# A change to a kernel

A Trainium2 kernel in Tile for eight cores. Each change is traced through the code before it is run; then its result is given, and at the end why.

## The inputs

From the reference program:

~~~python
D_MODEL = 1024
BATCH = 1
SEQ = 512
DEPTH = 2
N_MIXERS = 2
N_A_LAYERS = (DEPTH + 1) // 2
N_B_LAYERS = DEPTH // 2
SSM_GROUP = 16
SSM_GROUPS = D_MODEL // SSM_GROUP
SSM_STATE = 64
N_DIR = 2
DT_MIN = 1e-3
DT_MAX = 1e-1
CONV_WIDTH = 3
MEM_LEN = 256
XATTN_HEADS = 4
XATTN_HEAD_DIM = D_MODEL // XATTN_HEADS
D_FF = 4 * D_MODEL
EPS = 1e-6
kernel_name = "hybrid_s5_shortconv_encoder"
~~~

The reference program's inputs, by name, type and shape, before any split over the cores:

~~~text
x: bfloat16 [1, 512, 1024]
mem: bfloat16 [1, 256, 1024]
norm_mix: bfloat16 [2, 1024]
norm_xattn: bfloat16 [2, 1024]
norm_mem: bfloat16 [2, 1024]
norm_ffn: bfloat16 [2, 1024]
norm_final: bfloat16 [1024]
a_w_in: bfloat16 [1, 1024, 1024]
a_lambda_re: bfloat16 [1, 2, 64, 64]
a_lambda_im: bfloat16 [1, 2, 64, 64]
a_log_dt: bfloat16 [1, 2, 64]
a_b_re: bfloat16 [1, 2, 64, 64, 16]
a_b_im: bfloat16 [1, 2, 64, 64, 16]
a_c_re: bfloat16 [1, 2, 64, 16, 64]
a_c_im: bfloat16 [1, 2, 64, 16, 64]
a_d: bfloat16 [1, 64, 16]
a_w_glu: bfloat16 [1, 1024, 1024]
a_w_out: bfloat16 [1, 1024, 1024]
b_w_in: bfloat16 [1, 1024, 3072]
b_conv_w: bfloat16 [1, 3, 1024]
b_w_out: bfloat16 [1, 1024, 1024]
x_w_q: bfloat16 [2, 1024, 1024]
x_w_kv: bfloat16 [2, 1024, 2048]
x_w_o: bfloat16 [2, 1024, 1024]
f_w1: bfloat16 [2, 1024, 4096]
f_w2: bfloat16 [2, 4096, 1024]
~~~

## The kernel

This version passes the check below. Parts that the changes do not touch are left out, as marked.

~~~python
import math
from concourse import mybir
from concourse import masks
F32, BF16, F16 = mybir.dt.float32, mybir.dt.bfloat16, mybir.dt.float16
AF = mybir.ActivationFunctionType
OP = mybir.AluOpType
AX = mybir.AxisListType
ALL = ("core_a", "core_b", "hbm")
GROUPS = [list(range(8))]
EPS = 1e-6
MAGIC = 12582912.0
TWO_PI = 6.283185
HALF = 256
def input_shard_spec():
    col = (None, None, ALL)
    ssm = (None, None, ALL, None)
    ssm5 = (None, None, ALL, None, None)
    return {
        "x": col, "a_w_in": col, "a_w_glu": col, "a_w_out": col, "b_w_out": col,
        "x_w_o": col, "f_w1": col, "f_w2": (None, ALL, None),
        "x_w_q": (None, None, ("core_a", "core_b")),
        "a_lambda_re": ssm, "a_lambda_im": ssm, "a_log_dt": col,
# ... lines 23 to 27 left out
def kernel(tc, ins, outs):
# ... lines 29 to 34 left out
    with ExitStack() as st:
        cst = st.enter_context(tc.sbuf_pool(name="cst", bufs=1))
        wp = st.enter_context(tc.sbuf_pool(name="wp", bufs=1))
        wk = st.enter_context(tc.sbuf_pool(name="wk", bufs=2))
# ... lines 39 to 41 left out
        s5 = s5_scope.__enter__()
        def mm(shape=None, dt=F32):
            return pp.tile(shape or [128, 512], dt, name="mm", tag="mm", bufs=4)
        def mk(shape=None, dt=F32):
            return pp.tile(shape or [128, 512], dt, name="mk", tag="mk", bufs=1)
        def tr(shape, dt):
            return pp.tile(shape, dt, name="tr", tag="tr", bufs=2)
        def sm(shape, dt=F32):
            return pp.tile(shape, dt, name="sm", tag="sm", bufs=1)
        dma = nc.sync.dma_start
        V, S, G, T = nc.vector, nc.scalar, nc.gpsimd, nc.tensor
        gate = []
        def later(inst):
            for g in gate:
                tc.add_manual_dep(inst.ins, g.ins.name, mybir.DependencyInfo(
                    mybir.DependencyClass.Sync, mybir.DependencyReason.DATA), reason="load behind the exchange")
        def wload(name, src, n, parts=1, which=None, t=None):
            t = t or wp.tile([128, src.shape[0] // 128, n], BF16, name=name)
            v = src.rearrange("(k p) n -> p k n", p=128)
            kk = src.shape[0] // 128 // parts
            for i in which or range(parts):
                later(dma(out=t[:, i * kk:(i + 1) * kk], in_=v[:, i * kk:(i + 1) * kk]))
            return t
        PRE = S.preload_act_table_set
        PRE("natural_log_exp_and_others")
        xs = s5.tile([128, 4, 128], BF16, name="xs")
        gt = cst.tile([128, 128], BF16, name="gt")
        gt2 = cst.tile([128, 128], BF16, name="gt2")
        ldt = cst.tile([128, 2], BF16, name="ldt")
        V.memset(gt[:], 0.0)
        V.memset(gt2[:], 0.0)
        S.dma_start(out=xs[:], in_=ins["x"][0].rearrange("(b p) f -> p b f", p=128))
# ... lines 74 to 79 left out
        br = s5.tile([128, 8, 16], BF16, name="br")
        bi = s5.tile([128, 8, 16], BF16, name="bi")
        cr0 = s5.tile([128, 2, 64], BF16, name="cr0")
        ci0 = s5.tile([128, 2, 64], BF16, name="ci0")
# ... lines 84 to 88 left out
        db = s5.tile([128, 8, 16], BF16, name="db")
# ... lines 90 to 95 left out
        mem = cst.tile([128, 2, 1024], BF16, name="mem")
        w_k, w_v, w_q, w_o, w_1, w_2 = [], [], [], [], [], []
        def load_kv(i):
            w_k.append(wload(f"w_k{i}", ins["x_w_kv"][i][:, bass.ds(head * 256, 256)], 256))
            w_v.append(wload(f"w_v{i}", ins["x_w_kv"][i][:, bass.ds(head * 256 + 1024, 256)], 256))
        def load_layer(i):
            load_qo(i)
            load_1(i)
            load_2(i)
        def load_qo(i):
            w_q.append(wload(f"w_q{i}", ins["x_w_q"][i], 256))
            w_o.append(wload(f"w_o{i}", ins["x_w_o"][i], 128))
        def load_1(i):
            w_1.append(wload(f"w_1{i}", ins["f_w1"][i], 512, 2))
        def load_2(i):
            w_2.append(wload(f"w_2{i}", ins["f_w2"][i], 1024, 2))
        def warm(n):
            ps = mk()
            for _ in range(n):
                T.matmul(ps[:], idh[:], Zf[:, 0:512], start=True, stop=True)
        ET = mybir.EngineType
        order = tc.manual_schedule(engines={ET.PE, ET.Activation, ET.DVE})
        order.__enter__()
        idf = cst.tile([128, 128], F32, name="idf")
        masks.make_identity(nc, idf[:])
        idb = cst.tile([128, 128], BF16, name="idb")
        V.tensor_copy(idb[:], idf[:])
        idh = cst.tile([128, 128], F16, name="idh")
        V.tensor_copy(idh[:], idf[:])
        oneb = cst.tile([128, 1], BF16, name="oneb")
        V.memset(oneb[:], 1.0)
        epst = cst.tile([128, 1], F32, name="epst")
        V.memset(epst[:], EPS)
        halfpi = cst.tile([128, 1], F32, name="halfpi")
        V.memset(halfpi[:], math.pi / 2)
        ln16 = cst.tile([128, 1], F32, name="ln16")
        V.memset(ln16[:], -math.log(16.0))
        E = s5.tile([128, 18], F32, name="E")
# ... lines 134 to 139 left out
        K64 = s5.tile([128, 64], F32, name="K64")
        G.iota(K64[:], [[1, 64]], base=0, **io)
        Z = s5.tile([128, 8, 240], F16, name="Z")
        V.memset(Z[:], 0.0)
        SH = s5.tile([128, 352], F16, name="SH")
        G.memset(SH[:], 0.0)
        V.tensor_copy(SH[:, 112:240], idh[:])
        Zf = cst.tile([128, 512], F16, name="Zf")
        G.memset(Zf[:], 1.0)
        V.tensor_copy(Z[:, :, 112:128], idh[:].rearrange("p (g h) -> p g h", g=8))
        sent = []
        def allgather(stream, src, dst, pattern):
            with tc.collective(replica_groups=GROUPS, shared_outs=[dst], sems=1, stream=stream) as cc:
                (recv,) = cc.sems
                inc = cc.remote_dma_broadcast_einops(dst, src, remote_sem=recv, repeat=pattern)
                sent.append(cc.last_trigger)
                cc.wait_inc(recv, inc, acquire=[dst])
        def alltoall(stream, src, dst, pattern):
            with tc.collective(replica_groups=GROUPS, shared_outs=[dst], sems=1, stream=stream) as cc:
                (recv,) = cc.sems
                inc = cc.remote_dma_broadcast_einops(dst, src, remote_sem=recv, rearrange=pattern)
                sent.append(cc.last_trigger)
                cc.wait_inc(recv, inc, acquire=[dst])
        def norm_part(half, h, g, tag=""):
            w = h.shape[-1]
            pay = ex.tile([128, w // 2 + w // 128], F32, name=f"pay{half}{tag}", tag=f"pay{half}{tag}", bufs=1 if tag else None)
            sq = wk.tile([128, HALF], BF16, name="sq", tag="sq")
            S.activation(sq[:, 0:w], h, AF.Square)
            V.tensor_scalar(pay[:, 0:w // 2].bitcast(F16), h, g, None, op0=OP.mult)
            return pay, sq, w, tag
        def norm_send(half, part):
            pay, sq, w, tag = part
            nb = w // 128
            ps = sm([128, nb])
            for b in range(nb):
                T.matmul(ps[:, b:b + 1], sq[:, b * 128:(b + 1) * 128], oneb[:], start=True, stop=True)
            (S.copy if tag else V.tensor_copy)(pay[:, w // 2:], ps[:])
            ev = (e2 if tag else ex).tile([128, 8, w // 2 + nb], F32, name=f"ev{half}{tag}", tag=f"ev{half}{tag}", bufs=1)
            allgather(f"s{2 if tag == 'b' else half}", pay[:], ev[:], "R p f -> S p R f")
            return ev
        def send_norm(half, h, g):
            return norm_send(half, norm_part(half, h, g))
        def stats(ssv, nb, *powers, bias=0.0):
            t = wk.tile([128, nb], F32, name="sst", tag="sst", bufs=4)
            V.tensor_reduce(t[:], ssv.rearrange("p r b -> p b r"), axis=AX.X, op=OP.add)
            S.activation(t[:], t[:], AF.Ln, scale=1.0 / 1024, bias=epst[:])
            rs = []
            for power in powers:
                r = wk.tile([128, nb], F32, name="rst", tag="rst", bufs=6)
                S.activation(r[:], t[:], AF.Exp, scale=power, bias=bias)
                rs.append(r)
            return rs if len(rs) > 1 else rs[0]
        def rows(r, nb, name, ps=None):
            ps = tr([128, nb, 128], F32) if ps is None else ps
            for b in range(nb):
                T.transpose(ps[:, b, :], r[:, b:b + 1].to_broadcast([128, 128]), idf[:])
            t = wk.tile([128, HALF], F32, name=name, tag=name)[:, 0:nb * 128]
            S.activation(t, ps[:].rearrange("p b t -> p (b t)"), AF.Copy)
            return t
        def gathered(ps, w, rhs, n=8, col=slice(0, 128)):
            for k in range(n):
                T.matmul(ps, w[:, k, col], rhs(k), start=(k == 0), stop=(k == n - 1))
        def gains(src, name, alloc=None):
            gps = (alloc or tr)([128, 128], BF16)
            T.transpose(gps[:], src[:], idb[:])
            t = cst.tile([128, 128], F32, name=name)
            V.tensor_copy(t[:], gps[:])
            return t
        xps = tr([128, 4, 128], BF16)
        for b in range(4):
            T.transpose(xps[:, b, :], xs[:, b, :], idb[:])
        V.tensor_copy(gt[64:72, :].rearrange("g (r p) -> g r p", r=2), ldt[64:72, :].unsqueeze(2).to_broadcast([8, 2, 64]))
        gc0 = gains(gt, "gc0")
        h = [cst.tile([128, HALF], F32, name=f"h{c}") for c in range(2)]
        g_mix = [gc0[:, 32:33], gc0[:, 33:34]]
        evx = []
        xsq = wk.tile([128, 128], BF16, name="xsq", tag="xsq")
        for c in range(2):
            pay = ex.tile([128, HALF // 2 + 2], F32, name=f"pay{c}", tag=f"pay{c}")
            for b in range(2):
                S.activation(xsq[:], xs[:, 2 * c + b, :], AF.Square, accum_out=pay[:, HALF // 2 + b:HALF // 2 + b + 1])
            evx.append(pay)
        for c in range(2):
            pay = evx[c]
            S.activation(pay[:, 0:HALF // 2].bitcast(F16), xps[:, 2 * c:2 * c + 2, :].rearrange("p b t -> p (b t)"), AF.Copy, scale=g_mix[0])
            ev = ex.tile([128, 8, HALF // 2 + 2], F32, name=f"ev{c}", tag=f"ev{c}", bufs=1)
            allgather(f"s{c}", pay[:], ev[:], "R p f -> S p R f")
            evx[c] = ev
        gate[:] = sent[-2:]
        later(dma(out=mem[:], in_=ins["mem"][0].rearrange("(b p) f -> p b f", p=128)))
        load_kv(0)
        w_glu = wload("w_glu", ins["a_w_glu"][0], 128)
# ... lines 232 to 234 left out
        b_in = wp.tile([128, 3, 8, 128], BF16, name="b_in")
        b_out = None
        def b_in_load(s_):
            later(dma(out=b_in[:, s_], in_=ins["b_w_in"][0][:, bass.ds(pid * 128 + s_ * 1024, 128)].rearrange("(k p) n -> p k n", p=128)))
        lre, lim = gc0[:, 0:8], gc0[:, 8:16]
        sc = lambda n, w: s5.tile([128, 8, w], F32, name=n)
        s8 = lambda n: s5.tile([128, 8], F32, name=n)
        dt = s5.tile([128, 8], F32, name="dt")
# ... lines 243 to 250 left out
        alp = s5.tile([128, 8], F32, name="alp")
        tau = s5.tile([128, 8], F32, name="tau")
# ... lines 253 to 256 left out
        ang = s5.tile([128, 8, 18], F32, name="ang")
        rnd = s5.tile([128, 8, 18], F32, name="rnd")
        V.tensor_tensor(ang[:], Eb, tau[:].unsqueeze(2).to_broadcast([128, 8, 18]), op=OP.mult)
        V.tensor_tensor(mag[:], Eb, alp[:].unsqueeze(2).to_broadcast([128, 8, 18]), op=OP.mult)
        V.tensor_scalar(rnd[:], ang[:], MAGIC, MAGIC, op0=OP.add, op1=OP.subtract)
        V.tensor_tensor(ang[:], ang[:], rnd[:], op=OP.subtract)
        S.activation(mag[:], mag[:], AF.Exp)
        cps = tr([128, 2, 128], BF16)
        T.transpose(cps[:, 0, :], cr0[:].rearrange("q r p -> q (r p)"), idb[:])
        T.transpose(cps[:, 1, :], ci0[:].rearrange("q r p -> q (r p)"), idb[:])
        Cre = s5.tile([128, 8, 16], F16, name="Cre")
        nCim = s5.tile([128, 8, 16], F16, name="nCim")
        PRE("trig_and_small")
        sinp, cosp = sc("sinp", 18), sc("cosp", 18)
        S.activation(sinp[:], ang[:], AF.Sin, scale=TWO_PI)
        aang = s5.tile([128, 8, 18], F32, name="aang")
        S.activation(aang[:], ang[:], AF.Abs)
        S.activation(cosp[:], aang[:], AF.Sin, scale=-TWO_PI, bias=halfpi[:])
        rot = s5.tile([128, 8, 64], F32, name="rot")
        rrd = s5.tile([128, 8, 64], F32, name="rrd")
        V.tensor_tensor(rot[:], K64[:].unsqueeze(1).to_broadcast([128, 8, 64]), ang[:, :, 17:18].to_broadcast([128, 8, 64]), op=OP.mult)
        V.tensor_scalar(rrd[:], rot[:], MAGIC, MAGIC, op0=OP.add, op1=OP.subtract)
        V.tensor_tensor(rot[:], rot[:], rrd[:], op=OP.subtract)
        sinr = s5.tile([128, 8, 64], F16, name="sinr")
        cosr = s5.tile([128, 8, 64], F16, name="cosr")
        S.activation(sinr[:], rot[:], AF.Sin, scale=TWO_PI)
        arot = rrd
        S.activation(arot[:], rot[:], AF.Abs)
        S.activation(cosr[:], arot[:], AF.Sin, scale=-TWO_PI, bias=halfpi[:])
        PRE("natural_log_exp_and_others")
        CZ = s5.tile([128, 2, 2, 8, 16], F16, name="CZ")
        G.memset(CZ[:], 0.0)
        S.activation(Cre[:], cps[:, 0, :].rearrange("q (g h) -> q g h", g=8), AF.Copy)
        S.activation(nCim[:], cps[:, 1, :].rearrange("q (g h) -> q g h", g=8), AF.Copy, scale=-1.0)
        are, aim = [s5.tile([128, 8, 16], F16, name=n) for n in ("are", "aim")]
        ar1, ai1 = s5.tile([128, 8], F32, name="ar1"), s5.tile([128, 8], F32, name="ai1")
        V.tensor_tensor(ai1[:], mag[:, :, 16], sinp[:, :, 16], op=OP.mult)
        V.tensor_tensor(aim[:], mag[:, :, 0:16], sinp[:, :, 0:16], op=OP.mult)
        V.tensor_tensor(ar1[:], mag[:, :, 16], cosp[:, :, 16], op=OP.mult)
        V.tensor_tensor(are[:], mag[:, :, 0:16], cosp[:, :, 0:16], op=OP.mult)
        a1i = ai1[:]
        V.tensor_scalar(am1[:], ar1[:], -1.0, None, op0=OP.add)
# ... lines 299 to 307 left out
        def cmul(eng, o_re, o_im, xr, xi, yr, yi, shape, tag, neg=False, mid=None):
            t = []
            for n in range(2):
                big = s5.tile([128, 2, 6 if len(shape) == 4 else 8] + shape[2:], F16, name=f"{tag}{n}", tag=f"{tag}{n}", bufs=1)[:, :, 0:shape[1]]
                t += [big[:, 0], big[:, 1]]
            eng.tensor_tensor(t[0], xr, yr, op=OP.mult)
            eng.tensor_tensor(t[1], xi, yi, op=OP.mult)
            eng.tensor_tensor(o_re, t[0], t[1], op=OP.add if neg else OP.subtract)
            if mid:
                mid()
            eng.tensor_tensor(t[2], xr, yi, op=OP.mult)
            eng.tensor_tensor(t[3], xi, yr, op=OP.mult)
            return eng.tensor_tensor(o_im, t[2], t[3], op=OP.subtract if neg else OP.add)
        Bre = s5.tile([128, 8, 16], F16, name="Bre")
        Bim = s5.tile([128, 8, 16], F16, name="Bim")
        q3 = lambda t: t[:].unsqueeze(2).to_broadcast([128, 8, 16])
        rs = [stats(evx[c][:, :, HALF // 2:], 2, -0.5) for c in range(2)]
        cmul(V, Bre[:], Bim[:], q3(qre), q3(qim), br[:], bi[:], [128, 8, 16], "rq")
        dec = s5.tile([128, 8, 64], F32, name="dec")
        G.tensor_copy(dec[:], mag[:, :, 17:18].to_broadcast([128, 8, 64]))
        G.memset(dec[:, :, 0:1], 0.0)
        psu = []
        for c in range(2):
            ps = mm()
            gathered(ps[:, 0:HALF], w_in, lambda k: evx[c][:, k, 0:HALF // 2].bitcast(F16))
            psu.append(ps)
        rx = [rows(rs[c], 2, "rb") for c in range(2)]
        mss = cst.tile([128, 2], F32, name="mss")
        msq = wk.tile([128, 1024], BF16, name="msq", tag="mh", bufs=1)
        def mem_sq(b):
            S.activation(msq[:], mem[:, b, :], AF.Square, accum_out=mss[:, b:b + 1])
        usb = s5.tile([128, 8, 64], F16, name="usb")
        def put_u():
            for c in range(2):
                V.tensor_tensor(usb[:, :, c * 32:(c + 1) * 32].rearrange("p j k -> p k j"),
                                psu[c][:, 0:HALF].rearrange("p (k j) -> p k j", j=8),
                                rx[c][:].rearrange("p (k j) -> p k j", j=8), op=OP.mult)
        sh4 = [128, 8, 8, 16]
        pw = lambda t, o, gs: t[:, :, o:o + 8].unsqueeze(3).to_broadcast(sh4)[:, gs]
        vec = lambda t, gs: t[:].unsqueeze(2).to_broadcast(sh4)[:, gs]
        WTre = s5.tile(sh4, F16, name="WTre")
        WTim = s5.tile(sh4, F16, name="WTim")
        Cr = s5.tile(sh4, F16, name="Cr")
        nCi = s5.tile(sh4, F16, name="nCi")
        def cpart(gs):
            cmul(G, Cr[:, gs], nCi[:, gs], pw(are, 8, gs), pw(aim, 8, gs), vec(Cre, gs), vec(nCim, gs),
                 [128, gs.stop - gs.start, 8, 16], "pt", neg=True)
        for eng, tag, gs in ((G, "pt", slice(6, 8)), (V, "rv", slice(0, 6))):
            last = cmul(eng, WTre[:, gs], WTim[:, gs], pw(are, 0, gs), pw(aim, 0, gs), vec(Bre, gs), vec(Bim, gs),
                 [128, gs.stop - gs.start, 8, 16], tag, mid=put_u if eng is V else None)
            if eng is G:
                last_g = last
        dg = s5.tile([128, 8, 16], BF16, name="dg")
        with tc.issue_after(last_g.ins):
            G.tensor_tensor(dg[:], db[:], idf[:, 112:128].unsqueeze(1).to_broadcast([128, 8, 16]), op=OP.mult)
            for n, t in enumerate((Cre, nCim)):
                G.tensor_copy(CZ[0:64, 0, n], t[0:64])
                G.tensor_copy(CZ[64:128, 1, n], t[64:128])
        cpart(slice(0, 4))
        cpart(slice(4, 8))
        Win = []
        def win(t):
            o = s5.tile([128, 8, 128], F16, name=f"Win{len(Win)}")
            ps = mm([128, 8, 128], F16)
            for g in range(8):
                T.transpose(ps[:, g, :], t[:, g].rearrange("p j h -> p (j h)"), idh[:])
            S.activation(o[:], ps[:], AF.Copy)
            Win.append(o)
        win(WTre)
        psU = mm([128, 8, 64])
        for g in range(8):
            for j in range(8):
                T.matmul(psU[:, g, :], Z[:, g, (7 - j) * 16:(7 - j) * 16 + 128], usb[:, j, :], start=(j == 0), stop=(j == 7))
        U = s5.tile([128, 8, 64], F16, name="U")
        V.tensor_copy(U[:], psU[:])
        mem_sq(0)
        mem_sq(1)
        rm = cst.tile([128, 2], F32, name="rm")
        S.activation(rm[:], mss[:], AF.Ln, scale=1.0 / 1024, bias=epst[:])
        S.activation(rm[:], rm[:], AF.Exp, scale=-0.5)
        win(WTim)
        gc = gains(gt2, "gc", mk)
        memT = cst.tile([128, 8, 256], BF16, name="memT")
        memps = []
        for k2, al in enumerate((mk, mm)):
            ps = al([128, 4, 256], BF16)
            for k in range(4):
                for b in range(2):
                    T.transpose(ps[:, k, b * 128:(b + 1) * 128], mem[:, b, (k2 * 4 + k) * 128:(k2 * 4 + k + 1) * 128], idb[:])
            memps.append(ps)
        def mem_evac(k2):
            V.tensor_copy(memT[:, k2 * 4:(k2 + 1) * 4, :], memps[k2][:])
        mem_evac(0)
        mem_evac(1)
        w16 = []
        for n in range(2):
            ps = mm([128, 8, 64])
            for g in range(8):
                T.matmul(ps[0:64, g, 1:64], Win[n][:, g, 0:64], U[:, g, 0:63], start=True, stop=True)
                T.matmul(ps[64:128, g, 1:64], Win[n][:, g, 64:128], U[:, g, 63:0:-1], start=True, stop=True)
            o = s5.tile([128, 8, 64], F16, name=f"w16{n}")
            G.memset(o[:, :, 0:1], 0.0)
            (V.tensor_copy if n else S.copy)(o[:, :, 1:64], ps[:, :, 1:64])
            w16.append(o)
        psF = mm([128, 2, 8, 16])
        T.matmul(psF[:, 0], idb[:], dg[:], start=True, stop=False)
        for r in range(2):
            for g in range(8):
# ... lines 416 to 419 left out
        Fs = s5.tile([128, 2, 8, 16], F16, name="Fs")
        S.activation(Fs[:], psF[:], AF.Copy)
        s3 = [128, 8, 64]
        ta = lambda n, dt_=F16: s5.tile(s3, dt_, name=n, tag=n, bufs=1)
# ... lines 424 to 434 left out
        V.tensor_tensor_scan(f2(hr), f2(dec), f2(wr), 0.0, op0=OP.mult, op1=OP.add)
        V.tensor_tensor_scan(f2(hi_), f2(dec), f2(wi), 0.0, op0=OP.mult, op1=OP.add)
        sr, si = ta("sr"), ta("si")
        q1, q2, q3_, q4 = ta("p1"), ta("p2"), ta("p3"), ta("p4")
        for gs in (slice(0, 4), slice(4, 8)):
# ... lines 440 to 450 left out
        mh = ml = None
        def gained(i, ks, low=False):
            for k in ks:
                S.activation(mh[:, k, :], memT[:, k, :], AF.Copy, scale=g_mem[i][:, k:k + 1])
                if low:
                    lows(i, (k,))
        def lows(i, ks):
            for k in ks:
                V.scalar_tensor_tensor(ml[:, k, :], memT[:, k, :], g_mem[i][:, k:k + 1], mh[:, k, :], op0=OP.mult, op1=OP.subtract)
        def new_gained():
            nonlocal mh, ml
            mh = wk.tile([128, 8, 256], F16, name="mh", tag="mh", bufs=1)
            ml = wk.tile([128, 8, 256], F16, name="ml", tag="ml", bufs=1)
        kv = [tuple(cst.tile([128, 2, 256], F16, name=f"{n}{i}") for n in ("kh", "kl", "vv")) for i in range(2)]
        kps, vps = {}, {}
        def k_mm(i, d, low):
            if not low:
                kps[d] = (mk if d == 0 else tr)([128, 256], F32)
            for k in range(8):
                T.matmul(kps[d][:], w_k[i][:, k, d * 128:(d + 1) * 128], (ml if low else mh)[:, k, :],
                         start=(k == 0 and not low), stop=(k == 7 and low))
        def k_out(i, d):
            kh, kl, vv = kv[i]
            kf = wk.tile([128, 256], F32, name="kf", tag="kf")
            V.tensor_tensor(kf[:], kps[d][:], rmb[:], op=OP.mult)
            S.activation(kh[:, d, :], kf[:], AF.Copy)
            G.tensor_tensor(kl[:, d, :], kf[:], kh[:, d, :], op=OP.subtract)
        def v_mm(i, b, ks=range(8)):
            if ks[0] == 0:
                vps[b] = (mm if i == 0 else mk)([128, 256])
            for k in ks:
                T.matmul(vps[b][:], mh[:, k, b * 128:(b + 1) * 128], w_v[i][:, k, :], start=(k == 0), stop=(k == 7))
        def v_out(i, b):
            S.activation(kv[i][2][:, b, :], vps[b][:], AF.Copy, scale=rm[:, b:b + 1])
        new_gained()
        gained(0, range(3))
        M = s5.tile([128, 8, 128], F16, name="M")
        for j4 in range(2):
            ps = mm([128, 4, 8, 16])
            for jj in range(4):
                j = j4 * 4 + jj
                T.matmul(ps[:, jj], SH[:, 112 + (7 - j) * 16:240 + (7 - j) * 16], Fs[:, 0], start=True, stop=False)
                T.matmul(ps[:, jj], SH[:, 112 - j * 16:240 - j * 16], Fs[:, 1], start=False, stop=True)
            S.activation(M[:].rearrange("p g (j h) -> p j g h", j=8)[:, j4 * 4:(j4 + 1) * 4], ps[:], AF.Copy)
        gained(0, range(3, 8))
        rmb = rows(rm, 2, "rmb")
        k_mm(0, 0, False)
        k_mm(0, 1, False)
        zT = s5.tile([64, 8, 8, 16], F16, name="zT")
# ... lines 500 to 512 left out
        for c in range(2):
            t = cst.tile([128, HALF], F16, name=f"z{c}")
            V.tensor_copy(t[:].rearrange("p (k j) -> p j k", j=8), zps[:, :, c * 32:(c + 1) * 32])
            z.append(t)
            e = ex.tile([128, 8, HALF], F16, name=f"eg{c}", tag=f"eg{c}")
            allgather(f"s{c}", t[:], e[:], "R p f -> S p R f")
            evz.append(e)
        v_mm(0, 0)
        v_mm(0, 1)
        lows(0, range(4, 8))
        k_mm(0, 0, True)
        v_out(0, 0)
        v_out(0, 1)
        dgf = cst.tile([128, 128], BF16, name="dgf")
        S.activation(dgf[:], idf[:], AF.Copy, scale=g_fin)
        hf = [cst.tile([128, HALF], F16, name=f"hf{c}") for c in range(2)]
        dgw = cst.tile([128, 3, 128], BF16, name="dgw")
# ... lines 530 to 534 left out
        for c in range(2):
            ps = mm()
            gathered(ps[:, 0:HALF], w_glu, lambda k: evz[c][:, k, :])
            th = wk.tile([128, HALF], F16, name="th", tag="th")
            S.activation(th[:], ps[:, 0:HALF], AF.Tanh, scale=0.5)
            z2 = ex.tile([128, HALF], F16, name=f"z2{c}", tag=f"pl{c}")
            V.scalar_tensor_tensor(z2[:], th[:], 1.0, z[c][:], op0=OP.add, op1=OP.mult)
            e = ex.tile([128, 8, HALF], F16, name=f"eg{c}", tag=f"eg{c}")
            allgather(f"s{c}", z2[:], e[:], "R p f -> S p R f")
            evg.append(e)
        PRE("natural_log_exp_and_others")
        k_mm(0, 1, True)
        k_out(0, 0)
        k_out(0, 1)
        new_gained()
        gained(1, range(3))
        s5_scope.__exit__(None, None, None)
        wp = st.enter_context(tc.sbuf_pool(name="wp1", bufs=1, reuse_waits="tile"))
        e2 = st.enter_context(tc.sbuf_pool(name="e2", bufs=1, reuse_waits="tile"))
        def xattn_send(i, c, fill=None):
            sq = wk.tile([128, HALF], BF16, name="sq", tag="sq")
            S.activation(sq[:], h[c][:], AF.Square)
            fill() if fill else warm(3)
            ps = sm([128, 2])
            for b in range(2):
                T.matmul(ps[:, b:b + 1], sq[:, b * 128:(b + 1) * 128], oneb[:], start=True, stop=True)
            pay = e2.tile([128, 2, 128], F16, name=f"qp{c}", tag=f"qp{c}")
            V.tensor_scalar(pay[:], h[c][:].rearrange("p (e t) -> p e t", e=2), g_xat[i], None, op0=OP.mult)
            rep = e2.tile([128, 4, 2, 65], F32, name=f"qr{c}", tag=f"qr{c}", bufs=1)
            V.tensor_copy(rep[:, :, :, 0:64], pay[:].bitcast(F32).unsqueeze(1).to_broadcast([128, 4, 2, 64]))
            V.tensor_copy(rep[:, :, :, 64:65], ps[:].unsqueeze(1).unsqueeze(3).to_broadcast([128, 4, 2, 1]))
            ev = e2.tile([128, 8, 65], F32, name=f"qe{c}", tag=f"qe{c}", bufs=1)
            alltoall(f"s{c}", rep[:].rearrange("p a e t -> p (a e) t"), ev[:], "R p S f -> S p R f")
            return ev
        gate[:] = sent[-2:-1]
        b_in_load(0)
        qe = []
        for c in range(2):
            ps = mm()
            gathered(ps[:, 0:HALF], w_out, lambda k: evg[c][:, k, :])
            V.scalar_tensor_tensor(h[c][:], ps[:, 0:HALF], 0.5, h[c][:], op0=OP.mult, op1=OP.add)
            qe.append(xattn_send(0, c))
            if c == 0:
                gained(1, range(3, 6))
        gained(1, range(6, 8))
        gate[:] = sent[-1:]
        b_in_load(1)
        def b_out_load():
            nonlocal b_out
            b_out = wload("b_out", ins["b_w_out"][0], 128)
        def attention(i, qe, kv):
            kh, kl, vv = kv
            p_, out_ = [], []
            def start(c):
                return stats(qe[c][:, :, 64:65], 1, -0.5, bias=ln16[:])
            def query(c):
                ps = mm([128, 2, 128])
                for d in range(2):
                    for k in range(8):
                        T.matmul(ps[:, d, :], w_q[i][:, k, d * 128:(d + 1) * 128], qe[c][:, k, 0:64].bitcast(F16), start=(k == 0), stop=(k == 7))
                return ps
            def split(ps):
                qh = wk.tile([128, 2, 128], F16, name="qh", tag="qh")
                ql = wk.tile([128, 2, 128], F16, name="ql", tag="ql")
                S.activation(qh[:], ps[:], AF.Copy)
                V.tensor_tensor(ql[:], ps[:], qh[:], op=OP.subtract)
                return qh, ql
            def scores(q):
                qh, ql = q
                ps = mm()
                n = 0
                for a_, b_ in ((qh, kh), (ql, kh), (qh, kl)):
                    for d in range(2):
                        T.matmul(ps[:, 0:256], a_[:, d, :], b_[:, d, :], start=(n == 0), stop=(n == 5))
                        n += 1
                return ps
            def weights(ps, r16):
                mx = wk.tile([128, 1], F32, name="mx", tag="mx")
                V.reduce_max(mx[:], ps[:, 0:256], axis=AX.X)
                nm = wk.tile([128, 1], F32, name="nm", tag="nm")
                V.scalar_tensor_tensor(nm[:], mx[:], -1.0, r16[:], op0=OP.mult, op1=OP.mult)
                pe = wk.tile([128, 256], F16, name="pe", tag="pe")
                sm_ = wk.tile([128, 1], F32, name="smx", tag="smx")
                S.activation(pe[:], ps[:, 0:256], AF.Exp, scale=r16[:], bias=nm[:], accum_out=sm_[:])
                V.reciprocal(sm_[:], sm_[:])
                pn = wk.tile([128, 256], F16, name="pn", tag="pn")
                V.tensor_scalar(pn[:], pe[:], sm_[:], None, op0=OP.mult)
                return pn
            def turned(pn):
                pt = tr([128, 2, 128], F16)
                for b in range(2):
                    T.transpose(pt[:, b, :], pn[:, b * 128:(b + 1) * 128], idh[:])
                pts = wk.tile([128, 2, 128], F16, name="pts", tag="pts")
                V.tensor_copy(pts[:], pt[:])
                return pts
            def send_o(c, pts):
                ps = mm([128, 2, 128])
                for d in range(2):
                    for b in range(2):
                        T.matmul(ps[:, d, :], vv[:, b, d * 128:(d + 1) * 128], pts[:, b, :], start=(b == 0), stop=(b == 1))
                o = ex.tile([128, 2, 128], F16, name=f"o{c}", tag=f"pl{c}")
                S.activation(o[:], ps[:], AF.Copy)
                e = ex.tile([128, 8, 2, 128], F16, name=f"eg{c}", tag=f"eg{c}")
                allgather(f"s{c}", o[:].rearrange("p d t -> p (d t)"), e[:].rearrange("p r d t -> p r (d t)"), "R p f -> S p R f")
                out_.append(e)
# ... lines 640 to 658 left out
        def xattn_out(i, c, e):
            ps = mm([128, 2, 128])
            for k in range(8):
                T.matmul(ps[:], w_o[i][:, k, :], e[:, (k // 2) * 2:(k // 2) * 2 + 2, k % 2, :], start=(k == 0), stop=(k == 7))
            V.tensor_tensor(h[c][:], ps[:].rearrange("p e t -> p (e t)"), h[c][:], op=OP.add)
        def up(i, c, ev, a, ms):
            for m in ms:
                ps = mm()
                gathered(ps[:, 0:HALF], w_1[i], lambda k: ev[:, k, 0:HALF // 2].bitcast(F16), col=slice(m * 128, (m + 1) * 128))
                rl = wk.tile([128, HALF], F16, name="rl", tag="rl")
                S.activation(rl[:], ps[:, 0:HALF], AF.Relu)
                V.tensor_tensor(a[:, m, :], rl[:], rl[:], op=OP.mult)
        def down(i, c, a, mid={}, lo=0, hi=HALF, tag=""):
            w = hi - lo
            n = 512 // w
            part = e2.tile([128, 8, w], BF16, name=f"pt{c}{tag}", tag=f"pt{c}{tag}", bufs=1)
# ... lines 675 to 690 left out
            rv = e2.tile([128, 8, w], BF16, name=f"rv{c}{tag}", tag=f"rv{c}{tag}", bufs=1)
            alltoall(f"s{c + (lo > 0)}", part[:], rv[:], "R p S f -> S p R f")
            return rv
        def mlp_sum(rv, w=HALF):
            ps = mm()
            for r in range(8):
                T.matmul(ps[:, 0:w], idb[:], rv[:, r, :], start=(r == 0), stop=(r == 7))
            return ps
        def mlp_add(c, ps, r2, lo=0, hi=HALF, dst=None):
            w = hi - lo
            t = wk.tile([128, HALF], F32, name="mt", tag="mt")
            V.tensor_tensor(t[:, 0:w], ps[:, 0:w], r2[:, lo:hi], op=OP.mult)
            V.tensor_tensor(h[c][:, lo:hi] if dst is None else dst, t[:, 0:w], h[c][:, lo:hi], op=OP.add)
        def mlp_out(c, rv, r2, lo=0, hi=HALF, dst=None):
            mlp_add(c, mlp_sum(rv, hi - lo), r2, lo, hi, dst)
        def attn_ffn(i, qe):
            oe = attention(i, qe, kv[i])
            if i == 0:
                lows(1, range(4))
            ev = []
            xattn_out(i, 0, oe[0])
            part = norm_part(0, h[0][:], g_ffn[i])
            if i == 0:
                v_mm(1, 1)
            else:
                warm(3)
            ev.append(norm_send(0, part))
            if i == 0:
                v_out(1, 1)
            xattn_out(i, 1, oe[1])
            part = norm_part(1, h[1][:], g_ffn[i])
            if i == 0:
                k_mm(1, 0, False)
            else:
                warm(3)
            ev.append(norm_send(1, part))
            if i == 0:
                gate[:] = sent[-1:]
                b_out_load()
                load_qo(1)
                w_1.append(wload("w_11", ins["f_w1"][1], 512, 2, (0,)))
                lows(1, range(4, 8))
            else:
                warm(1)
            a = [e2.tile([128, 4, HALF], BF16, name="a", tag="a", bufs=2) for c in range(2)]
            st0 = stats(ev[0][:, :, HALF // 2:], 2, -1.0)
            up(i, 0, ev[0], a[0], range(4))
            st1 = stats(ev[1][:, :, HALF // 2:], 2, -1.0)
            up(i, 1, ev[1], a[1], range(1))
            rv0 = down(i, 0, a[0])
            if i == 0:
                gate[:] = sent[-1:]
                wload("w_11", ins["f_w1"][1], 512, 2, (1,), w_1[1])
            r20 = rows(st0, 2, "rb")
            up(i, 1, ev[1], a[1], range(1, 4))
            mlp_out(0, rv0, r20, dst=hf[0][:] if i else None)
            return a[1], st1
        zc = cst.tile([128, 514], F16, name="zc")
        G.memset(zc[:, 0:1], 0.0)
        G.memset(zc[:, 513:514], 0.0)
        def conv_in(ps, ev, s_, ks=range(8)):
            w = ps.shape[-1]
            for k in ks:
                T.matmul(ps, b_in[:, s_, k, :], ev[:, k, 0:w // 2].bitcast(F16), start=(k == 0), stop=(k == 7))
        def conv_z(v, b, r, lo):
            w = v.shape[-1]
            vr = wk.tile([128, HALF], F32, name="vr", tag="vr")
            V.tensor_tensor(vr[:, 0:w], v, r, op=OP.mult)
            V.tensor_tensor(zc[:, 1 + lo:1 + lo + w], b, vr[:, 0:w], op=OP.mult)
        def conv(c):
            ps = mm()
            for t_ in range(3):
                o = c * HALF + t_
                T.matmul(ps[:, 0:HALF], dgw[:, t_, :], zc[:, o:o + HALF], start=(t_ == 0), stop=(t_ == 2))
            return ps
        def conv_send(c, ps):
            zp = ex.tile([128, HALF], F16, name=f"zp{c}", tag=f"pl{c}")
            V.tensor_tensor(zp[:], ps[:, 0:HALF], gcs[c][:], op=OP.mult)
            e = ex.tile([128, 8, HALF], F16, name=f"eg{c}", tag=f"eg{c}")
            allgather(f"s{c}", zp[:], e[:], "R p f -> S p R f")
            ecv.append(e)
        ecv = []
        gcs = [wk.tile([128, HALF], F32, name="gcc", tag="gcc") for _ in range(2)]
# ... lines 774 to 776 left out
        def send_first():
            evc[0] = norm_send(0, part)
# ... lines 779 to 782 left out
        ps = mlp_sum(rva, 128)
# ... lines 784 to 789 left out
        ra, rb = stats(evc[0][:, :, HALF // 2:], 2, -1.0, -0.5)
        ps = mlp_sum(rvb, 128)
        mlp_add(1, ps, r21, 128, HALF)
        pb = norm_part(1, h[1][:, 128:HALF], g_mix[1], "b")
        ra, rb = rows(ra, 2, "rc"), rows(rb, 2, "rd")
# ... lines 795 to 812 left out
        rb = rows(rb_, 1, "rc")
# ... lines 814 to 823 left out
        qe = []
# ... lines 825 to 832 left out
        def fin_part(hf):
            sq = wk.tile([128, HALF], BF16, name="sq", tag="sq")[:, 0:hf.shape[-1]]
            S.activation(sq, hf, AF.Square)
            return hf, sq
        def fin_send(c, part, lo, hi):
# ... lines 838 to 845 left out
            pay = ex.tile([128, 65 * nb], F32, name=f"fp{c}{lo}", tag=f"fp{c}{lo}", bufs=1)
            V.tensor_copy(pay[:, 0:64 * nb].bitcast(F16), pt[:].rearrange("p b f -> p (b f)"))
            S.copy(pay[:, 64 * nb:], ps[:])
            ev = e2.tile([128, 8, 65 * nb], F32, name=f"fe{c}{lo}", tag=f"fe{c}{lo}", bufs=1)
            allgather(f"s{c + (lo > 0)}", pay[:], ev[:], "R p f -> S p R f")
            return ev
        def emit(c, ev, lo, b, r, eng):
            tag = "pt0" if c == 0 else "pt1a" if lo == 0 else "rv1b"
            w = HALF if c == 0 else 128
            if (c, lo) not in outs_:
                outs_[c, lo] = e2.tile([128, 8, w], BF16, name=tag, tag=tag, bufs=1)[:].rearrange("p r (b f) -> p (r b) f", f=128)
# ... lines 857 to 868 left out
        def send_first():
            evf[0] = fin_send(0, part0, 0, HALF)
# ... lines 871 to 882 left out
        rb = stats(eb[:, :, 64:], 1, -0.5)
# ... lines 884 to 886 left out
~~~

## The check

Each version is built for the chip and then run in the instruction-level simulator with its race detector on. The run must end, and the outputs must be finite and agree with the reference within bounds. A version can fail by a data race, a semaphore race, a deadlock, NaN or inf, wrong values, a read of memory that it has not written, or a refusal by the build. The simulator fills memory that was never written with NaN and refuses most reads of bytes that still belong to an earlier tile. Tile gives a tile its slot at its first write; tiles of one tag take their slots in the order in which the code first writes them, while other ready work may be reordered; a deadlock over slots is found when the kernel is built. The race detector takes semaphore waits and drains, with what follows from them, as order. Queue order serves between TensorE's matmuls and transposes, except in the row-tile case below; on another engine it does not order a compute instruction's write after an earlier compute instruction's read, whatever the distance. It also counts as data races, when nothing orders them, two engines on one PSUM bank and 32-partition quadrant, reads included; two matmuls from different row tiles of one tiling mode into one bank and quadrant; and two Pool instructions in which different Q7 cores both read or both write the same 16 partitions, the cores being counted from each operand's start partition. A wait on an engine's compute instruction covers its earlier compute instructions. Most reads of SBUF or PSUM bytes last written under another tensor's name are refused, padding included.

## Change 1, to the kernel above

~~~diff
--- before.py
+++ after.py
@@ -140,13 +140,12 @@
         K64 = s5.tile([128, 64], F32, name="K64")
         G.iota(K64[:], [[1, 64]], base=0, **io)
         Z = s5.tile([128, 8, 240], F16, name="Z")
-        V.memset(Z[:], 0.0)
+        G.memset(Z[:], 0.0)
         SH = s5.tile([128, 352], F16, name="SH")
         G.memset(SH[:], 0.0)
         V.tensor_copy(SH[:, 112:240], idh[:])
         Zf = cst.tile([128, 512], F16, name="Zf")
         G.memset(Zf[:], 1.0)
-        V.tensor_copy(Z[:, :, 112:128], idh[:].rearrange("p (g h) -> p g h", g=8))
         sent = []
         def allgather(stream, src, dst, pattern):
             with tc.collective(replica_groups=GROUPS, shared_outs=[dst], sems=1, stream=stream) as cc:
@@ -203,7 +202,7 @@
             gps = (alloc or tr)([128, 128], BF16)
             T.transpose(gps[:], src[:], idb[:])
             t = cst.tile([128, 128], F32, name=name)
-            V.tensor_copy(t[:], gps[:])
+            (S.copy if alloc else V.tensor_copy)(t[:], gps[:])
             return t
         xps = tr([128, 4, 128], BF16)
         for b in range(4):
@@ -218,13 +217,11 @@
             pay = ex.tile([128, HALF // 2 + 2], F32, name=f"pay{c}", tag=f"pay{c}")
             for b in range(2):
                 S.activation(xsq[:], xs[:, 2 * c + b, :], AF.Square, accum_out=pay[:, HALF // 2 + b:HALF // 2 + b + 1])
-            evx.append(pay)
-        for c in range(2):
-            pay = evx[c]
             S.activation(pay[:, 0:HALF // 2].bitcast(F16), xps[:, 2 * c:2 * c + 2, :].rearrange("p b t -> p (b t)"), AF.Copy, scale=g_mix[0])
             ev = ex.tile([128, 8, HALF // 2 + 2], F32, name=f"ev{c}", tag=f"ev{c}", bufs=1)
             allgather(f"s{c}", pay[:], ev[:], "R p f -> S p R f")
-            evx[c] = ev
+            evx.append(ev)
+        warm(8)
         gate[:] = sent[-2:]
         later(dma(out=mem[:], in_=ins["mem"][0].rearrange("(b p) f -> p b f", p=128)))
         load_kv(0)
@@ -261,9 +258,6 @@
         V.tensor_scalar(rnd[:], ang[:], MAGIC, MAGIC, op0=OP.add, op1=OP.subtract)
         V.tensor_tensor(ang[:], ang[:], rnd[:], op=OP.subtract)
         S.activation(mag[:], mag[:], AF.Exp)
-        cps = tr([128, 2, 128], BF16)
-        T.transpose(cps[:, 0, :], cr0[:].rearrange("q r p -> q (r p)"), idb[:])
-        T.transpose(cps[:, 1, :], ci0[:].rearrange("q r p -> q (r p)"), idb[:])
         Cre = s5.tile([128, 8, 16], F16, name="Cre")
         nCim = s5.tile([128, 8, 16], F16, name="nCim")
         PRE("trig_and_small")
@@ -276,18 +270,10 @@
         rrd = s5.tile([128, 8, 64], F32, name="rrd")
         V.tensor_tensor(rot[:], K64[:].unsqueeze(1).to_broadcast([128, 8, 64]), ang[:, :, 17:18].to_broadcast([128, 8, 64]), op=OP.mult)
         V.tensor_scalar(rrd[:], rot[:], MAGIC, MAGIC, op0=OP.add, op1=OP.subtract)
-        V.tensor_tensor(rot[:], rot[:], rrd[:], op=OP.subtract)
-        sinr = s5.tile([128, 8, 64], F16, name="sinr")
-        cosr = s5.tile([128, 8, 64], F16, name="cosr")
-        S.activation(sinr[:], rot[:], AF.Sin, scale=TWO_PI)
-        arot = rrd
-        S.activation(arot[:], rot[:], AF.Abs)
-        S.activation(cosr[:], arot[:], AF.Sin, scale=-TWO_PI, bias=halfpi[:])
-        PRE("natural_log_exp_and_others")
+        G.tensor_tensor(rot[:], rot[:], rrd[:], op=OP.subtract)
+        V.tensor_copy(Z[:, :, 112:128], idh[:].rearrange("p (g h) -> p g h", g=8))
         CZ = s5.tile([128, 2, 2, 8, 16], F16, name="CZ")
         G.memset(CZ[:], 0.0)
-        S.activation(Cre[:], cps[:, 0, :].rearrange("q (g h) -> q g h", g=8), AF.Copy)
-        S.activation(nCim[:], cps[:, 1, :].rearrange("q (g h) -> q g h", g=8), AF.Copy, scale=-1.0)
         are, aim = [s5.tile([128, 8, 16], F16, name=n) for n in ("are", "aim")]
         ar1, ai1 = s5.tile([128, 8], F32, name="ar1"), s5.tile([128, 8], F32, name="ai1")
         V.tensor_tensor(ai1[:], mag[:, :, 16], sinp[:, :, 16], op=OP.mult)
@@ -295,6 +281,9 @@
         V.tensor_tensor(ar1[:], mag[:, :, 16], cosp[:, :, 16], op=OP.mult)
         V.tensor_tensor(are[:], mag[:, :, 0:16], cosp[:, :, 0:16], op=OP.mult)
         a1i = ai1[:]
+        areX, aimX = [s5.tile([128, 7, 8, 16], F16, name=n) for n in ("areX", "aimX")]
+        for o_, i_ in ((aimX, aim), (areX, are)):
+            S.activation(o_[:], i_[:, 0:7, 0:8].unsqueeze(3).to_broadcast([128, 7, 8, 16]), AF.Copy)
         V.tensor_scalar(am1[:], ar1[:], -1.0, None, op0=OP.add)
         t8 = s8("t8")
         V.tensor_tensor(tmp8[:], a1i, lim, op=OP.mult)
@@ -308,7 +297,7 @@
         def cmul(eng, o_re, o_im, xr, xi, yr, yi, shape, tag, neg=False, mid=None):
             t = []
             for n in range(2):
-                big = s5.tile([128, 2, 6 if len(shape) == 4 else 8] + shape[2:], F16, name=f"{tag}{n}", tag=f"{tag}{n}", bufs=1)[:, :, 0:shape[1]]
+                big = s5.tile([128, 2, (4 if eng is G else 7) if len(shape) == 4 else 8] + shape[2:], F16, name=f"{tag}{n}", tag=f"{tag}{n}", bufs=1)[:, :, 0:shape[1]]
                 t += [big[:, 0], big[:, 1]]
             eng.tensor_tensor(t[0], xr, yr, op=OP.mult)
             eng.tensor_tensor(t[1], xi, yi, op=OP.mult)
@@ -321,7 +310,13 @@
         Bre = s5.tile([128, 8, 16], F16, name="Bre")
         Bim = s5.tile([128, 8, 16], F16, name="Bim")
         q3 = lambda t: t[:].unsqueeze(2).to_broadcast([128, 8, 16])
-        rs = [stats(evx[c][:, :, HALF // 2:], 2, -0.5) for c in range(2)]
+        PRE("natural_log_exp_and_others")
+        sx = s5.tile([128, 4], F32, name="sx")
+        rsx = s5.tile([128, 4], F32, name="rsx")
+        for c in range(2):
+            V.tensor_reduce(sx[:, 2 * c:2 * c + 2], evx[c][:, :, HALF // 2:].rearrange("p r b -> p b r"), axis=AX.X, op=OP.add)
+        S.activation(sx[:], sx[:], AF.Ln, scale=1.0 / 1024, bias=epst[:])
+        S.activation(rsx[:], sx[:], AF.Exp, scale=-0.5)
         cmul(V, Bre[:], Bim[:], q3(qre), q3(qim), br[:], bi[:], [128, 8, 16], "rq")
         dec = s5.tile([128, 8, 64], F32, name="dec")
         G.tensor_copy(dec[:], mag[:, :, 17:18].to_broadcast([128, 8, 64]))
@@ -331,11 +326,12 @@
             ps = mm()
             gathered(ps[:, 0:HALF], w_in, lambda k: evx[c][:, k, 0:HALF // 2].bitcast(F16))
             psu.append(ps)
-        rx = [rows(rs[c], 2, "rb") for c in range(2)]
-        mss = cst.tile([128, 2], F32, name="mss")
-        msq = wk.tile([128, 1024], BF16, name="msq", tag="mh", bufs=1)
-        def mem_sq(b):
-            S.activation(msq[:], mem[:, b, :], AF.Square, accum_out=mss[:, b:b + 1])
+        cps = sm([128, 2, 128], BF16)
+        T.transpose(cps[:, 0, :], cr0[:].rearrange("q r p -> q (r p)"), idb[:])
+        T.transpose(cps[:, 1, :], ci0[:].rearrange("q r p -> q (r p)"), idb[:])
+        S.activation(Cre[:], cps[:, 0, :].rearrange("q (g h) -> q g h", g=8), AF.Copy)
+        S.activation(nCim[:], cps[:, 1, :].rearrange("q (g h) -> q g h", g=8), AF.Copy, scale=-1.0)
+        rx = [rows(rsx[:, 2 * c:2 * c + 2], 2, "rb") for c in range(2)]
         usb = s5.tile([128, 8, 64], F16, name="usb")
         def put_u():
             for c in range(2):
@@ -352,11 +348,10 @@
         def cpart(gs):
             cmul(G, Cr[:, gs], nCi[:, gs], pw(are, 8, gs), pw(aim, 8, gs), vec(Cre, gs), vec(nCim, gs),
                  [128, gs.stop - gs.start, 8, 16], "pt", neg=True)
-        for eng, tag, gs in ((G, "pt", slice(6, 8)), (V, "rv", slice(0, 6))):
-            last = cmul(eng, WTre[:, gs], WTim[:, gs], pw(are, 0, gs), pw(aim, 0, gs), vec(Bre, gs), vec(Bim, gs),
-                 [128, gs.stop - gs.start, 8, 16], tag, mid=put_u if eng is V else None)
-            if eng is G:
-                last_g = last
+        gs = slice(7, 8)
+        last_g = cmul(G, WTre[:, gs], WTim[:, gs], pw(are, 0, gs), pw(aim, 0, gs), vec(Bre, gs), vec(Bim, gs), [128, 1, 8, 16], "pt")
+        gs = slice(0, 7)
+        cmul(V, WTre[:, gs], WTim[:, gs], areX[:], aimX[:], vec(Bre, gs), vec(Bim, gs), [128, 7, 8, 16], "rv", mid=put_u)
         dg = s5.tile([128, 8, 16], BF16, name="dg")
         with tc.issue_after(last_g.ins):
             G.tensor_tensor(dg[:], db[:], idf[:, 112:128].unsqueeze(1).to_broadcast([128, 8, 16]), op=OP.mult)
@@ -367,38 +362,30 @@
         cpart(slice(4, 8))
         Win = []
         def win(t):
-            o = s5.tile([128, 8, 128], F16, name=f"Win{len(Win)}")
             ps = mm([128, 8, 128], F16)
             for g in range(8):
                 T.transpose(ps[:, g, :], t[:, g].rearrange("p j h -> p (j h)"), idh[:])
-            S.activation(o[:], ps[:], AF.Copy)
+            o = s5.tile([128, 8, 128], F16, name=f"Win{len(Win)}")
             Win.append(o)
-        win(WTre)
+            return o, ps
+        o, ps = win(WTre)
+        S.activation(o[:], ps[:], AF.Copy)
+        gc = gains(gt2, "gc", mk)
+        PRE("trig_and_small")
+        sinr = s5.tile([128, 8, 64], F16, name="sinr")
+        cosr = s5.tile([128, 8, 64], F16, name="cosr")
+        S.activation(sinr[:], rot[:], AF.Sin, scale=TWO_PI)
+        arot = rrd
+        S.activation(arot[:], rot[:], AF.Abs)
+        S.activation(cosr[:], arot[:], AF.Sin, scale=-TWO_PI, bias=halfpi[:])
         psU = mm([128, 8, 64])
         for g in range(8):
             for j in range(8):
                 T.matmul(psU[:, g, :], Z[:, g, (7 - j) * 16:(7 - j) * 16 + 128], usb[:, j, :], start=(j == 0), stop=(j == 7))
         U = s5.tile([128, 8, 64], F16, name="U")
         V.tensor_copy(U[:], psU[:])
-        mem_sq(0)
-        mem_sq(1)
-        rm = cst.tile([128, 2], F32, name="rm")
-        S.activation(rm[:], mss[:], AF.Ln, scale=1.0 / 1024, bias=epst[:])
-        S.activation(rm[:], rm[:], AF.Exp, scale=-0.5)
-        win(WTim)
-        gc = gains(gt2, "gc", mk)
-        memT = cst.tile([128, 8, 256], BF16, name="memT")
-        memps = []
-        for k2, al in enumerate((mk, mm)):
-            ps = al([128, 4, 256], BF16)
-            for k in range(4):
-                for b in range(2):
-                    T.transpose(ps[:, k, b * 128:(b + 1) * 128], mem[:, b, (k2 * 4 + k) * 128:(k2 * 4 + k + 1) * 128], idb[:])
-            memps.append(ps)
-        def mem_evac(k2):
-            V.tensor_copy(memT[:, k2 * 4:(k2 + 1) * 4, :], memps[k2][:])
-        mem_evac(0)
-        mem_evac(1)
+        o, ps = win(WTim)
+        V.tensor_copy(o[:], ps[:])
         w16 = []
         for n in range(2):
             ps = mm([128, 8, 64])
@@ -407,8 +394,15 @@
                 T.matmul(ps[64:128, g, 1:64], Win[n][:, g, 64:128], U[:, g, 63:0:-1], start=True, stop=True)
             o = s5.tile([128, 8, 64], F16, name=f"w16{n}")
             G.memset(o[:, :, 0:1], 0.0)
-            (V.tensor_copy if n else S.copy)(o[:, :, 1:64], ps[:, :, 1:64])
+            S.copy(o[:, :, 1:64], ps[:, :, 1:64])
             w16.append(o)
+        memT = cst.tile([128, 8, 256], BF16, name="memT")
+        for k2, al in enumerate((mk, mm)):
+            ps = al([128, 4, 256], BF16)
+            for k in range(4):
+                for b in range(2):
+                    T.transpose(ps[:, k, b * 128:(b + 1) * 128], mem[:, b, (k2 * 4 + k) * 128:(k2 * 4 + k + 1) * 128], idb[:])
+            S.copy(memT[:, k2 * 4:(k2 + 1) * 4, :], ps[:])
         psF = mm([128, 2, 8, 16])
         T.matmul(psF[:, 0], idb[:], dg[:], start=True, stop=False)
         for r in range(2):
@@ -458,8 +452,10 @@
             for k in ks:
                 V.scalar_tensor_tensor(ml[:, k, :], memT[:, k, :], g_mem[i][:, k:k + 1], mh[:, k, :], op0=OP.mult, op1=OP.subtract)
         def new_gained():
-            nonlocal mh, ml
+            nonlocal mh
             mh = wk.tile([128, 8, 256], F16, name="mh", tag="mh", bufs=1)
+        def new_low():
+            nonlocal ml
             ml = wk.tile([128, 8, 256], F16, name="ml", tag="ml", bufs=1)
         kv = [tuple(cst.tile([128, 2, 256], F16, name=f"{n}{i}") for n in ("kh", "kl", "vv")) for i in range(2)]
         kps, vps = {}, {}
@@ -482,8 +478,6 @@
                 T.matmul(vps[b][:], mh[:, k, b * 128:(b + 1) * 128], w_v[i][:, k, :], start=(k == 0), stop=(k == 7))
         def v_out(i, b):
             S.activation(kv[i][2][:, b, :], vps[b][:], AF.Copy, scale=rm[:, b:b + 1])
-        new_gained()
-        gained(0, range(3))
         M = s5.tile([128, 8, 128], F16, name="M")
         for j4 in range(2):
             ps = mm([128, 4, 8, 16])
@@ -492,10 +486,9 @@
                 T.matmul(ps[:, jj], SH[:, 112 + (7 - j) * 16:240 + (7 - j) * 16], Fs[:, 0], start=True, stop=False)
                 T.matmul(ps[:, jj], SH[:, 112 - j * 16:240 - j * 16], Fs[:, 1], start=False, stop=True)
             S.activation(M[:].rearrange("p g (j h) -> p j g h", j=8)[:, j4 * 4:(j4 + 1) * 4], ps[:], AF.Copy)
-        gained(0, range(3, 8))
-        rmb = rows(rm, 2, "rmb")
-        k_mm(0, 0, False)
-        k_mm(0, 1, False)
+        new_gained()
+        new_low()
+        gained(0, range(8))
         zT = s5.tile([64, 8, 8, 16], F16, name="zT")
         for g4 in range(2):
             ps = mm([64, 4, 128])
@@ -517,12 +510,14 @@
             e = ex.tile([128, 8, HALF], F16, name=f"eg{c}", tag=f"eg{c}")
             allgather(f"s{c}", t[:], e[:], "R p f -> S p R f")
             evz.append(e)
+        k_mm(0, 0, False)
+        k_mm(0, 1, False)
         v_mm(0, 0)
-        v_mm(0, 1)
         lows(0, range(4, 8))
-        k_mm(0, 0, True)
-        v_out(0, 0)
-        v_out(0, 1)
+        mss = cst.tile([128, 2], F32, name="mss")
+        rm = cst.tile([128, 2], F32, name="rm")
+        for b in range(2):
+            S.activation(WTre[:].bitcast(BF16).rearrange("p g j h -> p (g j h)"), mem[:, b, :], AF.Square, accum_out=mss[:, b:b + 1])
         dgf = cst.tile([128, 128], BF16, name="dgf")
         S.activation(dgf[:], idf[:], AF.Copy, scale=g_fin)
         hf = [cst.tile([128, HALF], F16, name=f"hf{c}") for c in range(2)]
@@ -543,9 +538,17 @@
             allgather(f"s{c}", z2[:], e[:], "R p f -> S p R f")
             evg.append(e)
         PRE("natural_log_exp_and_others")
-        k_mm(0, 1, True)
-        k_out(0, 0)
-        k_out(0, 1)
+        S.activation(rm[:], mss[:], AF.Ln, scale=1.0 / 1024, bias=epst[:])
+        S.activation(rm[:], rm[:], AF.Exp, scale=-0.5)
+        v_mm(0, 1)
+        k_mm(0, 0, True)
+        rmb = None
+        def rest():
+            nonlocal rmb
+            k_mm(0, 1, True)
+            rmb = rows(rm, 2, "rmb")
+        v_out(0, 0)
+        v_out(0, 1)
         new_gained()
         gained(1, range(3))
         s5_scope.__exit__(None, None, None)
@@ -573,8 +576,10 @@
             ps = mm()
             gathered(ps[:, 0:HALF], w_out, lambda k: evg[c][:, k, :])
             V.scalar_tensor_tensor(h[c][:], ps[:, 0:HALF], 0.5, h[c][:], op0=OP.mult, op1=OP.add)
-            qe.append(xattn_send(0, c))
+            qe.append(xattn_send(0, c, None if c else rest))
             if c == 0:
+                k_out(0, 0)
+                k_out(0, 1)
                 gained(1, range(3, 6))
         gained(1, range(6, 8))
         gate[:] = sent[-1:]
@@ -706,6 +711,7 @@
         def attn_ffn(i, qe):
             oe = attention(i, qe, kv[i])
             if i == 0:
+                new_low()
                 lows(1, range(4))
             ev = []
             xattn_out(i, 0, oe[0])
~~~

### Trace

1. Hunks in order.
- `Z` memset moves from V to G, and the copy into `Z[:, :, 112:128]` moves later.
- `gains` evacuates with `S.copy` when `alloc` is given.
- The two exchange loops merge, and `warm(8)` (tag mk) is added.
- `cps` leaves tag tr here.
- The `rot` subtract goes to Pool; the Sin block for `sinr`/`cosr` and the Cre/nCim copies leave; `PRE` moves.
- `areX`, `aimX` [128,7,8,16] F16 are added.
- `cmul` scratch becomes 4 (G) or 7 (V) groups.
- `stats` becomes `sx`/`rsx` [128,4].
- `cps` comes back on tag sm; `mem_sq` goes.
- The WT split changes from 6+2 to 7+1.
- `win` returns (o, ps); `gc`, `sinr`/`cosr`, the memT block and the `rm` block move.
- `new_low` splits from `new_gained`.
- The layer-0 K/V work is reordered; Square scratch goes to `WTre`.
- `rest` does the low half of K 1 and `rmb`; `k_out` follows the first `xattn_send`.

2. `Z`. `G.memset(Z[:], 0.0)` covers 8x240 columns and `V.tensor_copy(Z[:, :, 112:128], ...)` follows in program order, with `idh` written earlier by V. The first reader is psU: slice (7-j)*16 to +128, so j=0 gives 112:240, j=4 gives 48:176 and j=7 gives 0:128. All bytes are written under that name, and Tile draws the cross-engine edges G to V to PE.

3. Exchange loop. On trip c=0, ACT squares blocks 0 and 1 into pay columns 128 and 129, then writes columns 0:128 as 256 F16 and sends. Trip c=1 uses blocks 2 and 3, tag `pay1`. `evx.append(ev)` leaves evx = [ev0, ev1], the same contents as before, and `sent` still gains two entries before `gate[:] = sent[-2:]`. `warm(8)` reads `idh` and `Zf`, both written above, and writes one mk bank that nobody reads. The next mk tile is `gains(gt2, "gc", mk)`, also a PE write, so queue order serves.

4. Pool subtract on `rot`. Does Pool touch PSUM or split cores? `rot` and `rrd` are SBUF F32 [128,8,64], both starting at partition 0, so core k keeps its own 16 partitions. V writes both first. Later `S.activation(arot[:], rot[:], AF.Abs)` overwrites `rrd` after the Pool read; ACT already depends on that Pool result through `rot`.

5. Activation tables. Order on ACT: mag Exp (first set), `PRE` trig, sinp, Abs, cosp, the copies to aimX and areX, `PRE` natural log, Ln and Exp on `sx`, copies, `PRE` trig, sinr, Abs, cosr, then Copy work. The Ln and Exp for `rm` are placed after the later `PRE("natural_log_exp_and_others")`. No printed Ln or Exp falls under trig. The Trainium skill says that cheap functions such as copy sit in every set.

6. `areX`/`aimX`. Written by ACT from `i_[:, 0:7, 0:8]` broadcast over h; V's cmul for gs 0:7 reads all of it. The former operand was `pw(are, 0, gs)`, the same values in the same (g, j, h) order. Could ACT and V wait in a ring? ACT waits on V's `aim` and `are`, which need sinp/cosp, earlier on ACT. No ring. G writes WTre[:, 7:8] and V writes 0:7: together all 8 groups.

7. `cmul` scratch. "pt" calls take 1, 4 and 4 groups out of 4; "rv" takes 7 of 7; "rq" has a 3-long shape and takes 8 of 8. No overrun. Space: areX and aimX add 3,584 bytes, rv adds 1,024, pt gives back 2,048, sx and rsx are small. Growth is about 2.6 KiB; the s5 total cannot be formed with lines left out.

8. The CZ copies start at partition 64, so their cores differ from those of `G.memset(CZ[:], 0.0)`. What orders them? Tile's tracked dependency on `CZ`, whose bytes the earlier memset writes, makes each copy wait for that memset; `tc.issue_after(last_g.ins)` only keeps them behind the G cmul in issue order. The cmul stays on G with one group and tag "pt"; `last_g` is still its last instruction. Cre's writer moved later on ACT, and the copies and `cpart` both follow it.

9. `sx`/`rsx`. c=0 fills columns 0:2 and c=1 fills 2:4, before the Ln over all 4. `rows(rsx[:, 2 * c:2 * c + 2], 2, "rb")` slices an AP by `b:b+1`, giving the same [128,1] operand.

10. PSUM slots, first part. Eight banks: mm 4, mk 1, tr 2, sm 1. `cps` [128,2,128] BF16 takes 512 bytes of sm and is freed by two ACT copies. mm first writes: psu0, psu1, win(WTre), psU, win(WTim), w16 twice, memT half, psF. The fifth needs psu0 free: `put_u` reads it on V inside the rv cmul, ahead of `V.tensor_copy(o[:], ps[:])`. The sixth needs psu1, the seventh win(WTre) via ACT, the eighth psU via V; all precede. mk goes warm, gps (ACT copy), memT half 0 (2,048 bytes, ACT copy), kps[0].

11. `win`. `o` is appended before its write, but both copies (ACT for 0, V for 1) come before the w16 matmuls that read `Win[n]`. Each w16 evacuation reads columns 1:64 on both halves, exactly those written.

12. K and V, layer 0. `new_gained`, `new_low`, then `gained(0, range(8))` before any K matmul. kps[0] holds mk from `k_mm(0, 0, False)` to `k_out(0, 0)`. Does a `warm` land between? `xattn_send(0, c, None if c else rest)` passes `rest` for c=0, so `warm(3)` is skipped; for c=1 PE waits for the `kf` read on V, which comes ahead of h[1] there. No ring among the printed lines. kps[1] holds one tr slot and `rows(rm, 2, "rmb")` takes the other. Neither accumulating bank sees another start between its halves.

13. vps[0], two z2 tiles and vps[1] take four mm slots; w_out for c=0 reuses a z2 slot already read on ACT. `v_out` for both stands ahead of that on ACT.

14. `gained(1, range(3))` first-writes a new mh. Old readers `v_mm(0, 0)`, `v_mm(0, 1)`, both high K halves and `lows` are all issued earlier. `k_mm(0, 1, True)` in `rest` reads `ml`, still the layer-0 tile, because `new_low()` runs only after attention in `attn_ffn(0, ...)`. The new ml is written by `lows(1, range(4))` and `range(4, 8)`. `lows(0, range(4))` and the z steps are in lines left out; printed lines do not decide them.

15. `rmb`: `nonlocal` binds the kernel's variable, set in `rest` before `k_out` uses it. `rm` comes from `mss`, filled by the two Squares.

16. The Square scratch is `WTre[:].bitcast(BF16)`: 1,024 two-byte elements for [128,1024]. Its PE readers are tracked under the same name, no printed line reads it later, and `s5_scope.__exit__` follows.

17. Weighing. No certain or likely fault was met. The riskiest new access is the late `k_mm(0, 1, True)` against tile replacement of mh/ml; `new_low()` after attention closes it. Next is mk being held across the first `xattn_send`, closed by the `rest` fill. The remaining doubt is s5 space and the left-out lines. The forecast is a pass.

Verdict before the run: it passes the check (chance of passing: 82 in 100).

### Result

The version passed the check.

## Why change 1 passed

A near version read memory that it had not written, or went out of bounds:

~~~text
concourse.bass_interp.WorkerFailure: Worker process crashed during simulation: 1 (exit code 1), 3 (exit code 1), 4 (exit code 1), 6 (exit code 1), 7 (exit code 1), 8 (exit code 1)
Worker 1 raised RuntimeError: Attempt to read data for sbuf tensor ml_839 (id: 148) accessed memory that's potentially conflicting with
- ml_671 (line 457, id: 129)
(The other workers' errors are in this exception's `raised`, and on stderr.)
~~~

From that version to this one:

~~~diff
--- before.py
+++ after.py
@@ -453,6 +453,8 @@
                 V.scalar_tensor_tensor(ml[:, k, :], memT[:, k, :], g_mem[i][:, k:k + 1], mh[:, k, :], op0=OP.mult, op1=OP.subtract)
         def new_gained():
-            nonlocal mh, ml
+            nonlocal mh
             mh = wk.tile([128, 8, 256], F16, name="mh", tag="mh", bufs=1)
+        def new_low():
+            nonlocal ml
             ml = wk.tile([128, 8, 256], F16, name="ml", tag="ml", bufs=1)
         kv = [tuple(cst.tile([128, 2, 256], F16, name=f"{n}{i}") for n in ("kh", "kl", "vv")) for i in range(2)]
@@ -486,4 +488,5 @@
             S.activation(M[:].rearrange("p g (j h) -> p j g h", j=8)[:, j4 * 4:(j4 + 1) * 4], ps[:], AF.Copy)
         new_gained()
+        new_low()
         gained(0, range(8))
         zT = s5.tile([64, 8, 8, 16], F16, name="zT")
@@ -709,4 +712,5 @@
             oe = attention(i, qe, kv[i])
             if i == 0:
+                new_low()
                 lows(1, range(4))
             ev = []
~~~

The riskiest spot is the late `k_mm(0, 1, True)`. It now runs inside `rest`, during the first `xattn_send`, after the second `new_gained()`. `k_mm` looks up the name `ml` when it is called, so whatever tile `ml` names then is the one that PE reads.

In the near version `new_gained()` rebound both `mh` and `ml`. By the time `rest` ran, `ml` was a fresh layer-1 tile that no `lows(1, ...)` had written. The one slot of tag `ml` still held the layer-0 tile. The message says the same: a read of `ml_839` conflicts with `ml_671`. It does not name the instruction, but no line is left out between the rebinding and the call of `rest`, so the first read of the unwritten tile in program order is `k_mm(0, 1, True)`, the one printed use of `ml` between the rebinding and the first `lows(1, ...)`.

Here `new_gained()` rebinds only `mh`, and the second `new_low()` comes right before `lows(1, range(4))`, which makes the first write to the new tile. `rest` therefore reads the layer-0 low half. The rule comes from the check's text: a tile gets its slot at its first write, and most reads of bytes that still belong to an earlier tile are refused.

In the kernel before the change, `k_mm(0, 1, True)` stood before the second `new_gained()`, so the joint rebinding was harmless there.

On a chip. No chip run of this version is shown, and a pass in the simulator leaves that open.

The trace in hindsight. The forecast was right. Step 14 decided it: `rest` reads "still the layer-0 tile, because `new_low()` runs only after attention".

Step 8 is false in "The CZ copies start at partition 64": of the four copies, two start at 0 (`t[0:64]`) and two at 64. Step 13 is false in "two z2 tiles": `z2` is an `ex` tile, and the four `mm` tiles are vps[0], two `w_glu` sums and vps[1].

Steps 7 and 14 left the s5 total and `lows(0, range(4))` open, since their lines are left out. The pass settles that the pools fit and that those lines cause no failure in the simulator.

To carry over. When a matmul is deferred into a callback that reads a rebindable tile name, check which tile the name holds when the callback runs, and that this tile has been written by then.
